# Transformer forward pass: attention, gated linear attention and hybrid compressed-attention layers

A Trainium2 kernel in Tile, and a series of changes to it. Each change is traced through the code, then its result is given.

The kernel runs a stack of mixers and feed-forward blocks over 512 tokens of width 1024; `split_to` turns an fp32 operand into a high and a low part, and `mm3` sums three matmuls into a PSUM bank. Tiles come from tagged pools, such as "mid" with seven slots and the PSUM tag "ps", and Tile places the semaphores from the order in which the code emits reads and writes. That order is steered in Python: `clk` adds up estimated TensorE time, `after` queues a callback with a delay and a tag, `tick` pops what is due, and `ensure` pops until no entry carries a given tag. In `hybrid_mixer`, `attend` pipelines `scores`, `probs` and `values` per unit and calls `fill` at the end of each `turn`. `fill` advances a generator that computes the compressed keys and values (`hidden`) and then the convolution branch (`conv_steps`).

## The inputs

The reference program's inputs, by name, type and shape:

~~~text
x: float32 [1, 512, 1024]
norm_mix_g: float32 [2, 1024]
norm_ffn_g: float32 [2, 1024]
ev_w_in: float32 [1, 1024, 2560]
ev_a_ln_g: float32 [1, 512]
ev_a_ln_b: float32 [1, 512]
ev_a_ws: float32 [1, 8, 128, 128]
ev_a_bs: float32 [1, 8, 128]
ev_q_g: float32 [1, 64]
ev_k_g: float32 [1, 64]
ev_w_out: float32 [1, 1024, 1024]
od_w_in: float32 [1, 1024, 3088]
od_w_a2: float32 [1, 16, 512]
od_b_a: float32 [1, 512]
od_head_g: float32 [1, 256]
od_w_out: float32 [1, 1024, 1024]
ffn_w_gate: float32 [2, 1024, 2816]
ffn_w_up: float32 [2, 1024, 2816]
ffn_conv_w: float32 [2, 3, 2816]
ffn_conv_b: float32 [2, 2816]
ffn_w_down: float32 [2, 2816, 1024]
positions_2: int32 [1, 512]
ffn1_norm_pre_2: float32 [2, 1024]
ffn1_w_gate_2: float32 [2, 1024, 2816]
ffn1_w_up_2: float32 [2, 1024, 2816]
ffn1_w_down_2: float32 [2, 2816, 1024]
ffn1_norm_post_2: float32 [2, 1024]
mix_norm_pre_2: float32 [2, 1024]
w_in_2: float32 [2, 1024, 2840]
cmp_pe_k_2: float32 [2, 32, 64]
cmp_w1_k_2: float32 [2, 2048, 256]
cmp_w2_k_2: float32 [2, 256, 64]
cmp_pe_v_2: float32 [2, 32, 64]
cmp_w1_v_2: float32 [2, 2048, 256]
cmp_w2_v_2: float32 [2, 256, 64]
conv_w_2: float32 [2, 3, 512]
attn_out_norm_2: float32 [2, 512]
conv_out_norm_2: float32 [2, 512]
w_out_2: float32 [2, 1024, 1024]
mix_norm_post_2: float32 [2, 1024]
ffn2_norm_pre_2: float32 [2, 1024]
ffn2_w_gate_2: float32 [2, 1024, 2816]
ffn2_w_up_2: float32 [2, 1024, 2816]
ffn2_w_down_2: float32 [2, 2816, 1024]
ffn2_norm_post_2: float32 [2, 1024]
~~~

## The kernel

This version passes the check below. Parts that the changes do not touch are left out, as marked.

~~~python
from contextlib import ExitStack
import heapq
import math
from itertools import chain
import concourse.bass as bass
import concourse.tile as tile
from concourse import mybir
F32 = mybir.dt.float32
F32R = mybir.dt.float32r
I32 = mybir.dt.int32
AF = mybir.ActivationFunctionType
ALU = mybir.AluOpType
AX = mybir.AxisListType
S = 512
D = 1024
NT = 4
KB = 8
FF = 2816
FB = 22
EPS = 1e-6
def rows(ap, n):
    return bass.AP(tensor=ap.tensor, offset=ap.offset, ap=[[0, 128], [1, n]])
HALF = [slice(0, 512), slice(512, 1024)]
def tok(t):
    return slice(t * 128, t * 128 + 128)
class Core:
    def __init__(self, ctx, tc):
        self.tc, self.nc = tc, tc.nc
        pool = lambda name, **k: ctx.enter_context(tc.tile_pool(name=name, **k))
# ... lines 30 to 38 left out
        self.mhalf = self.const.tile([128, 1], F32, name="mhalf")
        self.nc.vector.memset(self.mhalf, -0.5)
        self.x = [self.res.tile([128, D], F32, name=f"x{t}") for t in range(NT)]
        self.clk, self.seq, self.queue, self.inside = 0.0, 0, [], False
    def after(self, us, fn, tag=None):
        self.seq += 1
        heapq.heappush(self.queue, (self.clk + us, self.seq, tag, fn))
    def pop(self):
        fn = heapq.heappop(self.queue)[3]
        was, self.inside = self.inside, True
        fn()
        self.inside = was
    def tick(self):
        while not self.inside and self.queue and self.queue[0][0] <= self.clk:
            self.pop()
    def ensure(self, tag):
        while any(e[2] == tag for e in self.queue):
            self.pop()
    def flush(self):
        while self.queue:
            self.pop()
    def mm(self, out, a, b, start, stop, us=None, loose=False):
        r = self.nc.tensor.matmul(out, a, b, start=start, stop=stop, skip_group_check=loose)
        n = 1
        for d in b.shape[1:]:
            n *= d
        self.clk += us if us is not None else max(n, 128) * 0.42e-3
        self.tick()
        return r
    def tr(self, out, src):
        self.clk += 0.213
        self.nc.tensor.transpose(out, src, self.ident)
        self.tick()
    def mm3(self, out, a, b, start, stop):
        self.mm(out, a[0], b[0], start, False)
        self.mm(out, a[0], b[1], False, False)
        return self.mm(out, a[1], b[0], False, stop)
    def bank(self, shape=(128, 512)):
        return self.psum.tile(list(shape), F32, name="ps")
    def big(self, shape, dtype=F32, name="big"):
        return self.arena.tile(list(shape), dtype, name=name, tag="big", bufs=4)
    def mid(self, shape, dtype=F32, name="mid"):
        return self.arena.tile(list(shape), dtype, name=name, tag="mid", bufs=7)
    def small(self, n, name="sm"):
        return self.arena.tile([128, n], F32, name=name, tag="sm", bufs=1)
    def load(self, ap, shape):
        raw = self.wraw.tile(list(shape), F32, name="raw")
        self.nc.sync.dma_start(raw, ap)
        return raw
    def split_to(self, hi, lo, src):
        self.nc.scalar.copy(hi, src)
        self.nc.vector.tensor_sub(lo, src, hi.bitcast(F32))
    def piece(self, src):
        hi = self.wsp.tile(list(src.shape), F32R, name="wh")
        lo = self.wsp.tile(list(src.shape), F32R, name="wl")
        self.split_to(hi, lo, src)
        return hi, lo
    def rstd(self, ss, n, w, k=1.0):
        nc = self.nc
        r = self.tiny.tile([128, w], F32, name="rstd")
        nc.vector.tensor_scalar(r, ss, 1.0 / (n * k * k), EPS / (k * k), op0=ALU.mult, op1=ALU.add)
        nc.gpsimd.tensor_tensor(r, r, self.mhalf.to_broadcast([128, w]), op=ALU.pow)
        return r
    def new_xt(self):
        self.xh = self.big([128, KB, S], F32R, "xth")
        self.xl = self.big([128, KB, S], F32R, "xtl")
    def put_x(self, t, b, ps):
        dst = (slice(None), slice(4 * b, 4 * b + 4), tok(t))
        self.split_to(self.xh[dst], self.xl[dst], ps)
    def inv(self, ss, eps):
        nc = self.nc
        m = self.tiny.tile([128, 1], F32, name="rstd")
        nc.vector.tensor_scalar(m, ss[:, 0:1], ss[:, 1:2], eps, op0=ALU.add, op1=ALU.add)
        nc.gpsimd.tensor_tensor(m, m, self.mhalf, op=ALU.pow)
        return m
    def norm_in(self, t, g, wait, put, acc=None):
        nc = self.nc
        x = self.x[t]
        acc = acc or [self.bank() for _ in range(2)]
        xp = self.tmp.tile([128, D], F32, name="xn")
        ss = self.tiny.tile([128, 2], F32, name="ss2")
# ... lines 120 to 124 left out
        dg = self.diag.tile([128, 128], F32, name="dg")
        self.normed = nc.vector.tensor_scalar(dg, self.ident, r, None, op0=ALU.mult).ins
        def pe():
            for b in range(2):
                ps = self.bank((128, 4, 128))
                for j in range(4):
                    self.mm(ps[:, j], xp[:, tok(4 * b + j)], dg, True, True, us=0.213)
                put(t, b, ps)
        self.after(wait, pe, ("xt", t))
    def new_forms(self):
        self.sums = []
        self.raw4 = self.big([128, 4, 4, 256], F32, "raw4")
        self.forms = {}
        for n in ("11", "12", "22", "s1", "s2", "s3", "s4"):
            f = self.mid([128, 2, 4, 256], F32R, "f" + n)
            self.forms[n] = f[:, 0], f[:, 1]
    def put_forms(self, t, b, ps):
# ... lines 142 to 144 left out
        def form(n, src):
            self.split_to(self.forms[n][0][:, :, c], self.forms[n][1][:, :, c], src)
        if t % 2 == 0:
            form(("11", "12")[b], ps)
            nc.scalar.copy(q[b], ps)
        elif b == 0:
            self.a21 = ps
            nc.scalar.copy(q[2], ps)
        else:
            a21 = self.a21
            form("22", ps)
            def sums():
# ... lines 157 to 163 left out
                form("s4", q[1])
            self.sums.append(sums)
    def need_x(self, *ts):
        for t in ts:
            self.ensure(("xt", t))
    def outproj(self, wd, n, part, late, finish, order=None):
        acc = [[self.bank() for _ in range(2)] for _ in range(NT)]
        hs, ws, raw = [], [], None
        def step(t, k):
            for b in range(2):
                self.mm3(acc[t][b], (hs[k][0][:, tok(t)], hs[k][1][:, tok(t)]), ws[k][b], k == 0, k == n - 1)
# ... lines 175 to 184 left out
        for t in range(NT):
            for k in range(n - late, n):
                step(t, k)
            finish(t, acc[t])
    def proj_tok(self, w, c0, n, evac, tok_outer=False):
        ws = []
        for q in range(2):
            raw = self.load(w[q * 512:q * 512 + 512, c0:c0 + n].rearrange("(k p) c -> p k c", p=128), (128, 4, n))
            ws += [self.piece(raw[:, r]) for r in range(4)]
        def step(ps, t, k):
            self.mm3(ps[:, :n], (self.xh[:, k, tok(t)], self.xl[:, k, tok(t)]), ws[k], k == 0, k == KB - 1)
        if tok_outer:
            for t in range(NT):
                self.need_x(t)
                ps = self.bank()
                for k in range(KB):
                    step(ps, t, k)
                    yield
                evac(t, ps)
        else:
            self.need_x(*range(NT))
            ps = [self.bank() for _ in range(NT)]
            for k in range(KB):
                for t in range(NT):
                    step(ps[t], t, k)
                    yield
            for t in range(NT):
                evac(t, ps[t])
    def proj_feat(self, w, c0, n, evac):
        self.need_x(*range(NT))
        raw = self.load(w[:, c0:c0 + n].rearrange("(k p) c -> p k c", p=128), (128, KB, n))
        w2 = [self.piece(raw[:, 4 * q:4 * q + 4]) for q in range(2)]
        ps = self.bank()
        for k in range(KB):
            self.mm3(ps[:n], [w[:, k % 4] for w in w2[k // 4]], (self.xh[:, k], self.xl[:, k]), k == 0, k == KB - 1)
            yield
        evac(ps)
    def ffn(self, wg, wu, wd, finish, conv=None, late=4):
# ... lines 223 to 228 left out
        X = self.forms
        def hp(p):
            return h3[p // 4][:, 2 * (p % 4):2 * (p % 4) + 2]
        def weights(w, p):
# ... lines 233 to 239 left out
            nc.gpsimd.tensor_sub(b21, b11, b21)
            def rest():
                for i, src in ((6, b11), (7, b12), (3, b22)):
                    r[i] = self.piece(src)
            return r, b21, rest
        def prod(bank, c0, form, w, start):
            f = X[form]
            out = bank[:, c0:c0 + 256]
            for k in range(4):
                a, b = (w[0][:, k], w[1][:, k]), (f[0][:, k], f[1][:, k])
                self.mm(out, a[0], b[0], start and k == 0, False, loose=True)
                self.mm(out, a[0], b[1], False, False, loose=True)
                self.mm(out, a[1], b[0], False, k == 3, loose=True)
        todo = [(w, n, p) for p in range(FB // 2) for n, w in ((0, wg), (1, wu))]
        live, ahead = {}, 2
        def quad(d, j, e):
            return d[:, j].rearrange("p (a e c) -> p a e c", a=2, e=2)[:, :, e]
        def half(bank, e):
            return bank[:, 256 * e:256 * e + 256].rearrange("p (a c) -> p a c", a=2)
# ... lines 259 to 268 left out
        def second(m):
            s = live[m]
            s.w[4] = self.piece(s.b21)
            prod(s.c, 256, "22", s.w[4], True)
# ... lines 273 to 285 left out
        def last(m):
# ... lines 287 to 295 left out
            else:
                c = self.tmp.tile([128, 2, S], F32, name="xn")
# ... lines 298 to 322 left out
        def part(f):
            q = jit[f // 2 % 2][:, f % 2]
            self.split_to(q[:, 0], q[:, 1], h3[f // 8][:, f % 8])
            return q[:, 0], q[:, 1]
        self.outproj(wd, FB, part, late, finish)
    def stack_q(self, q2, t, pt):
        nc = self.nc
        for e in range(2):
            src = pt[e * 64:e * 64 + 64]
            nc.scalar.copy(q2[0:64, e::2, tok(t)], src)
            nc.vector.tensor_sub(q2[64:128, e::2, tok(t)], src, q2[0:64, e::2, tok(t)].bitcast(F32))
    def attend(self, units, mask8, srings, prings, depth=3, fill=None, share=0.0):
        nc = self.nc
        ns, np_ = len(srings), len(prings)
        def scores(m, u):
            n = max(256, (u.i + 1) * 128)
            ps = self.bank()
            self.mm(ps[:, :n], u.q, u.kh[:, :n], True, False)
            self.mm(ps[:, :n], u.q, u.kl[:, :n], False, True)
            s = srings[m % ns]
            nm = self.tiny.tile([128, 1], F32, name="nm")
            den = self.tiny.tile([128, 1], F32, name="den")
            m0 = 384 - 128 * u.i
            nc.vector.tensor_tensor_reduce(out=s[:, :n], in0=ps[:, :n], in1=mask8[:, m0:m0 + n], scale=-0.125,
                                           scalar=3e38, op0=ALU.add, op1=ALU.min, accum_out=nm)
            nc.scalar.activation(s[:, :n], s[:, :n], AF.Exp, bias=nm, scale=-1.0, accum_out=den)
            rec = self.tiny.tile([128, 1], F32, name="rec")
            nc.vector.reciprocal(rec, den)
            dg = self.diag.tile([128, 128], F32, name="dg")
            if u.gate is None:
                nc.gpsimd.tensor_scalar(dg, self.ident, rec, None, op0=ALU.mult)
            else:
                nc.gpsimd.tensor_scalar(dg, self.ident, rec, u.gate, op0=ALU.mult, op1=ALU.mult)
            return lambda: probs(m, u, s, dg)
        def probs(m, u, s, dg):
            pt = self.bank()
            for j in range(u.i + 1):
                self.mm(pt[:, tok(j)], s[:, tok(j)], dg, True, True, us=0.213)
            hi, lo = prings[m % np_]
            n = (u.i + 1) * 128
            self.split_to(hi[:, :n], lo[:, :n], pt[:, :n])
            return lambda: values(u, hi, lo)
        def values(u, hi, lo):
            po = u.out()
            dst = po.tile[:64, tok(u.i)]
            with ExitStack() as st:
                if po.last is not None:
                    st.enter_context(self.tc.issue_after(po.last.ins))
                for j in range(u.i + 1):
                    vh, vl = u.v(j)
                    self.mm(dst, vh, hi[:, tok(j)], u.start and j == 0, False, us=0.056)
                    self.mm(dst, vh, lo[:, tok(j)], False, False, us=0.056)
                    po.last = self.mm(dst, vl, hi[:, tok(j)], False, u.stop and j == u.i, us=0.056)
            if u.done is not None:
                u.done()
        s1, s2 = [], []
        def turn():
            if s1:
                s2.append(s1.pop(0)())
            if len(s2) > 1 or not s1:
                s2.pop(0)()
            if fill is not None:
                fill(share)
        for m, u in enumerate(units):
            if u.before is not None:
                u.before()
            s1.append(scores(m, u))
            if len(s1) >= depth:
                turn()
        while s1 or s2:
            turn()
class Finish:
    def __init__(self, k, post=None, scale=1.0, pre=None, out=None, forms=False):
        self.k, self.post, self.scale, self.pre, self.out, self.forms = k, post, scale, pre, out, forms
        self.fresh, self.mix = True, None
    def start(self):
        self.buf = self.k.big([128, 2, D], F32, "gains")
        for e, g in enumerate((self.post, self.pre)):
            if g is not None:
                self.k.nc.sync.dma_start(self.buf[:, e], rows(g, D))
    def __call__(self, t, acc):
# ... lines 404 to 413 left out
        else:
            post = self.buf[:, 0]
            sq = k.tmp.tile([128, D], F32, name="xn")
            ss = k.tiny.tile([128, 2], F32, name="ss2")
# ... lines 418 to 434 left out
    def __init__(self, tile):
        self.tile, self.last = tile, None
class Unit:
    def __init__(self, **k):
        self.gate = self.done = self.before = None
        self.start = self.stop = True
        self.__dict__.update(k)
def go(gen):
    for _ in gen:
        pass
def even_mixer(k, p, late, finish):
# ... lines 446 to 463 left out
    def ev_v(t, ps):
        g = k.tmp.tile([128, 512], F32, name="xn")
        nc.scalar.activation(g, ps, AF.Gelu)
        st = k.tiny.tile([128, 6], F32, name="st")
        mv = k.tiny.tile([128, 2], F32, name="mv")
# ... lines 469 to 487 left out
        def pe():
            pt = k.bank()
            for t in range(NT):
                k.tr(pt[:, tok(t)], ug[:, t, tok(f)])
            nc.scalar.copy(aT[:, f], pt)
# ... lines 493 to 497 left out
    def qk_norm(ps, g, dst):
        p3 = ps.rearrange("p (h c) -> p h c", h=8)
        sq = k.tmp.tile([128, 512], F32, name="xn")
        nc.scalar.activation(sq, ps, AF.Square)
        ss = k.tiny.tile([128, 8], F32, name="ss8")
# ... lines 503 to 506 left out
    def ev_q(t, ps):
        qn = k.tmp.tile([128, 8, 64], F32, name="xn")
        qk_norm(ps, gq, qn)
        def pe():
            pt = k.bank((128, 4, 128))
            for j in range(4):
                k.tr(pt[:, j], qn[:, 2 * j:2 * j + 2])
            k.stack_q(q2, t, pt)
        k.after(4, pe, "q")
# ... lines 516 to 526 left out
    def keys(h):
        kd = k.tmp.tile([128, NT, 2, 64], F32, name="xn")
        nc.gpsimd.tensor_copy(kd, kn[:, :, h].unsqueeze(2).to_broadcast([128, NT, 2, 64]))
        def pe():
            pk = k.bank()
            for t in range(NT):
                k.tr(pk[:, tok(t)], kd[:, t])
            k.split_to(khr[:, h % 4], klr[:, h % 4], pk)
        return pe
    units, kf = [], {}
    for h in range(8):
        po = Bank(None)
        def out(po=po):
            if po.tile is None:
                po.tile = k.bank()
            return po
        def done(po=po, h=h):
            b = (h % 2) * 64
            nc.scalar.copy(oT[b:b + 64, h // 2], po.tile[:64])
# ... lines 546 to 558 left out
    def part(f):
        hh, hl = hs[:, f % 4], hs[:, 4 + f % 4]
        k.split_to(hh, hl, aT[:, f] if f < 4 else oT[:, f - 4])
        return hh, hl
    k.outproj(p["w_out"], 8, part, late, finish)
def gla_mixer(k, p, late, finish):
    nc, tc = k.nc, k.tc
    SC = 128 ** -0.5
    v = k.big([128, NT, D], F32, "v")
    wa = k.tmp.tile([16, 512], F32, name="xn")
# ... lines 569 to 573 left out
    def ev_v(t, ps, c):
        nc.scalar.copy(v[:, t, c:c + 512], ps)
# ... lines 576 to 578 left out
    ga = k.tmp.tile([16, S], F32, name="xn")
    def ev_ga(ps):
        nc.scalar.copy(ga, ps[:16])
        k.after(2, log_a, "ga")
# ... lines 583 to 605 left out
    def exps(h):
        bh = b[:, h].rearrange("p (t c) -> p t c", t=NT)
        d = k.tmp.tile([128, NT, 128], F32, name="xn")
        d2 = k.tmp.tile([128, NT, 128], F32, name="xn")
# ... lines 610 to 616 left out
        nc.gpsimd.tensor_copy(dec[:, h], bh[:, :, 127])
        return d, d2, f, bh
    def ev_q(ps, h):
        d, d2, f, bh = e[h]
        p3 = ps.rearrange("p (t c) -> p t c", t=NT)
        q3 = qt[:, h].rearrange("p (t c) -> p t c", t=NT)
        nc.vector.scalar_tensor_tensor(q3, p3, SC, d, op0=ALU.mult, op1=ALU.mult)
        nc.vector.scalar_tensor_tensor(bh, p3, SC, bh, op0=ALU.mult, op1=ALU.mult)
        k.split_to(qsh[:, h], qsl[:, h], b[:, h])
    def ev_k(ps, h):
        d, d2, f, bh = e[h]
        p3 = ps.rearrange("p (t c) -> p t c", t=NT)
        nc.vector.tensor_mul(kt[:, h].rearrange("p (t c) -> p t c", t=NT), p3, d2)
        nc.vector.tensor_mul(ks[:, h].rearrange("p (t c) -> p t c", t=NT), p3, f)
    for h in range(4):
        e[h] = exps(h)
        go(k.proj_feat(p["w_in"], tok(h).start, 128, lambda ps: ev_q(ps, h)))
        go(k.proj_feat(p["w_in"], 512 + tok(h).start, 128, lambda ps: ev_k(ps, h)))
    rr = k.big([128, 2, NT, 512], F32, "r")
    r = [rr[:, c] for c in range(2)]
    for c in range(2):
        go(k.proj_tok(p["w_in"], 2048 + 512 * c, 512, lambda t, ps: nc.scalar.activation(r[c][:, t], ps, AF.Silu)))
    k.flush()
    H = k.big([128, KB * S], F32R, "H")
    L = k.big([128, KB * S], F32R, "L")
# ... lines 642 to 644 left out
    nc.sync.dma_start(low, p["low"])
    cut = lambda c, n: (H[:, c:c + n], L[:, c:c + n])
    def scores(t):
        ps = k.bank((128, 4, 128))
        for h in range(4):
            k.mm(ps[:, h], kt[:, h, tok(t)], qt[:, h, tok(t)], True, True, us=0.22)
        am = k.tmp.tile([128, 4, 128], F32, name="xn")
        nc.gpsimd.memset(am, 0.0)
        nc.vector.copy_predicated(am, low.bitcast(I32).unsqueeze(1).to_broadcast([128, 4, 128]), ps)
        k.split_to(*[a.rearrange("p (h c) -> p h c", h=4) for a in cut(3072 + 512 * (t % 2), 512)], am)
    def keys(t):
        ps = k.bank()
        for h in range(4):
            k.tr(ps[:, tok(h)], ks[:, h, tok(t)])
        k.split_to(*cut(1024 + 512 * (t % 2), 512), ps)
    def vals(t):
        k.split_to(*cut(0, 1024), v[:, t])
# ... lines 662 to 672 left out
    def outs(t):
        for g in range(2):
            ps = k.bank((128, 2, 256))
            for h in (2 * g, 2 * g + 1):
# ... lines 677 to 679 left out
                if t:
                    k.mm3(o, (qsh[:, h, tok(t)], qsl[:, h, tok(t)]), cut(2048 + 256 * h, 256), False, True)
            y = k.tmp.tile([128, 2, 256], F32, name="xn")
            ss = k.tiny.tile([128, 2], F32, name="ss2")
# ... lines 684 to 692 left out
    def turn(t):
        if not out:
            oh = k.big([128, KB, S], F32R, "oh")
            out["h"] = [oh[:, 0:4], oh[:, 4:8]]
# ... lines 697 to 705 left out
    for t in range(NT):
# ... lines 707 to 715 left out
        if t == NT - 1:
            for j in range(NT):
                turn(j)
    k.outproj(p["w_out"], 8, lambda f: (out["h"][f // 4][:, f % 4], out["l"][:, f]), late, finish)
NCMP = 31
def rope_tables(k, pos, inv_freq):
    nc = k.nc
    c16 = k.const.tile([128, NT, 16], F32, name="c16")
    s16 = k.const.tile([128, NT, 16], F32, name="s16")
    pi = k.tmp.tile([128, NT], I32, name="xn")
# ... lines 726 to 735 left out
    nc.vector.tensor_scalar(q, q, -big, None, op0=ALU.add)
    rest, part = 2 * math.pi, ang
    for bits in (5, 13, 21, None):
        c = rest if bits is None else math.floor(rest * 2.0 ** bits) / 2.0 ** bits
        rest -= c
        nc.vector.scalar_tensor_tensor(r, q, -c, part, op0=ALU.mult, op1=ALU.add)
        part = r
# ... lines 743 to 749 left out
    nc.vector.tensor_copy(c16[:, :, 8:16], c16[:, :, 0:8])
    return c16, s16
def hybrid_mixer(k, p, cs, late, finish):
    nc, tc = k.nc, k.tc
    w_in = p["w_in"]
    c16, s16 = cs
    cst = k.mid([128, 2048], F32, "cst")
    at = [0]
    def cell(*sh):
        n = math.prod(sh)
        c = cst[:, at[0]:at[0] + n]
        at[0] += n
        if len(sh) > 1:
            names = "abcd"[:len(sh)]
            c = c.rearrange(f"p ({' '.join(names)}) -> p {' '.join(names)}", **dict(zip(names, sh)))
        return c
    small = {}
    for n, sh in (("pe", (2, 16)), ("cw", (3, 4)), ("gn", (8,)), ("cm", (NT, NCMP)), ("rv", (1,)), ("causal", (640,))):
        small[n] = cell(*sh)
        nc.sync.dma_start(small[n], p[n])
    causal = small["causal"]
    w2k, w2v = cell(2, 2, 64), cell(2, 64)
    for e in range(2):
        nc.sync.dma_start(w2k[:, :, e], p["w2_k"].rearrange("(c p) d -> p c d", p=128))
    nc.sync.dma_start(w2v, p["w2_v"].rearrange("(c p) d -> p c d", p=128))
    gs, kc, vc, hk = cell(NT, 24), cell(2, 62), cell(2, 64), cell(2, 62)
    rab = cell(2, 8, 16)
    ra, rb = rab[:, 0], rab[:, 1]
    hu = rab.rearrange("p a b c -> p (a b c)")[:, 0:124].rearrange("p (c n) -> p c n", c=2)
    k2 = k.mid([128, 4, S], F32, "k2")
    kkt = k.big([128, 2, 4, S], F32R, "kk")
    vvt = k.mid([128, 2, NT, 2, 128], F32R, "vv")
    kk, vv = (kkt[:, 0], kkt[:, 1]), (vvt[:, 0], vvt[:, 1])
    misc = k.mid([128, 2048], F32, "misc")
    pc = misc[:, 0:1024].rearrange("p (g s) -> p g s", g=2)
    ring = [misc[:, 1024 + 256 * e:1280 + 256 * e] for e in range(4)]
    kds = [z.rearrange("p (g e c) -> p g e c", g=2, e=2) for z in ring]
    scs = [z.rearrange("p (h n) -> p h n", h=8) for z in ring]
    count = [0]
    def rope(x, t, nh):
        a, b = ra[:, :nh], rb[:, :nh]
        g = nc.gpsimd
        bc = lambda z, c0, c1: z[:, t, c0:c1].unsqueeze(1).to_broadcast([128, nh, c1 - c0])
        g.tensor_mul(a, x[:, :, 0:16], bc(c16, 0, 16))
        g.tensor_mul(b[:, :, 0:8], x[:, :, 8:16], bc(s16, 0, 8))
        g.tensor_mul(b[:, :, 8:16], x[:, :, 0:8], bc(s16, 8, 16))
        g.tensor_add(x[:, :, 0:16], a, b)
    def keys(t, src, kind):
        kd = kds[count[0] % 4]
        count[0] += 1
        nc.scalar.copy(kd, src.rearrange("p (g c) -> p g c", g=2).unsqueeze(2).to_broadcast([128, 2, 2, 64]))
        rope(kd.rearrange("p g e c -> p (g e) c"), t, 4)
        def pe():
            ps = k.bank((128, 4, 128))
            for g in range(2):
                k.tr(ps[:, g], kd[:, g])
            k.split_to(kk[0][:, 2 * kind:2 * kind + 2, tok(t)], kk[1][:, 2 * kind:2 * kind + 2, tok(t)],
                       ps[:, :2])
        k.after(3, pe, ("kk", t))
    def ev_b(t, ps):
        cd = k.tmp.tile([128, 4, 2, 64], F32, name="xn")
        nc.scalar.copy(cd, ps[:, 0:256].rearrange("p (g c) -> p g c", g=4).unsqueeze(2).to_broadcast([128, 4, 2, 64]))
        def pe():
            pk = k.bank((128, 4, 128))
            for c in range(4):
                k.tr(pk[:, c], cd[:, c])
            c0 = t * 128
            nc.scalar.copy(k2[0:64, :, c0:c0 + 128], pk[0:64])
            e = 1 if t == 0 else 0
            nc.vector.tensor_copy(k2[64:128, :, c0 + e - 1:c0 + 127], pk[64:128, :, e:])
        k.after(1.5, pe, "k2")
        keys(t, ps[:, 256:384], 0)
        k.split_to(vv[0][:, t, 0], vv[1][:, t, 0], ps[:, 384:512])
    go(k.proj_tok(w_in, 512, 512, ev_b, tok_outer=True))
    flat = {}
    def flats(kind):
        f = k.tmp.tile([128, 16, 2, NCMP], F32, name="xn")
        for g in range(2):
            for u in range(2):
                src = k2[:, 2 * kind + g, 16 * u:496 + 16 * u].rearrange("p (n l e) -> p l n e", n=NCMP, l=8)
                nc.vector.tensor_add(f[:, 8 * u:8 * u + 8, g], src[:, :, :, 0],
                                     small["pe"][:, kind, 8 * u:8 * u + 8].unsqueeze(2).to_broadcast([128, 8, NCMP]))
        dst = k.mid([128, 16, 2, 2 * NCMP], F32R, "flat")
        k.split_to(dst[:, :, 0], dst[:, :, 1], f.rearrange("p l g n -> p l (g n)"))
        flat[kind] = dst
    def flats2():
        k.ensure("k2")
        flats(0)
        flats(1)
    k.after(4, flats2, "fl")
    def ev_c(t, ps):
        keys(t, ps[:, 0:128], 1)
        k.split_to(vv[0][:, t, 1], vv[1][:, t, 1], ps[:, 128:256])
        nc.scalar.activation(gs[:, t], ps[:, 256:280], AF.Exp, scale=-1.0)
        nc.vector.tensor_scalar(gs[:, t], gs[:, t], 1.0, None, op0=ALU.add)
        nc.vector.reciprocal(gs[:, t], gs[:, t])
    go(k.proj_tok(w_in, 1024, 280, ev_c, tok_outer=True))
    def ev_a(t, ps):
        rq = k.tmp.tile([128, 8, 64], F32, name="xn")
        nc.scalar.copy(rq, ps.rearrange("p (h c) -> p h c", h=8))
        def raw():
            pt = k.bank((128, 4, 128))
            for j in range(4):
                k.tr(pt[:, j], rq[:, 2 * j:2 * j + 2])
            nc.scalar.copy(qr[:, :, tok(t)], pt)
            rope(rq, t, 8)
            k.after(3, turned, ("q", t))
        def turned():
            pt = k.bank((128, 4, 128))
            for j in range(4):
                k.tr(pt[:, j], rq[:, 2 * j:2 * j + 2])
            k.stack_q(q2, t, pt)
        k.after(1, raw, ("q", t))
    nc.gpsimd.memset(kc, 0.0)
    def hidden(kind, w1):
        ps = k.bank()
        for q in range(2):
            raw = k.load(w1[q * 1024:q * 1024 + 1024].rearrange("(l p) c -> p l c", p=128), (128, 8, 256))
            for r in range(4):
                w = k.piece(raw[:, 2 * r:2 * r + 2])
                for l in range(2):
                    m = 8 * q + 2 * r + l
                    f = flat[kind][:, m].rearrange("p e c -> p (e c)")
                    k.mm(ps[:124, :256], f, w[0][:, l], m == 0, False)
                    k.mm(ps[:124, :256], f, w[1][:, l], False, m == 15)
                    yield
        h = k.tmp.tile([124, 256], F32, name="xn")
        nc.scalar.copy(h, ps[:124, :256])
        k.after(2, lambda: turned_h(kind, h), "pc")
    def turned_h(kind, h):
        ps = k.bank((128, 2, 2, 62))
        for c in range(2):
            k.clk += 0.21
            nc.tensor.transpose(ps[:, c].rearrange("p e n -> p (e n)"), h[:, tok(c)], k.ident[:124, :124])
        nc.scalar.copy(hk, ps[:, :, 0])
        nc.vector.tensor_add(hk, ps[:, :, 1], hk)
        v = nc.vector
        v.tensor_mul(hu, hk, hk)
        v.tensor_scalar(hu, hu, 0.044715, 1.0, op0=ALU.mult, op1=ALU.add)
        v.tensor_mul(hu, hu, hk)
        nc.scalar.activation(hu, hu, AF.Exp, scale=-2 * (2 / math.pi) ** 0.5)
        v.tensor_scalar(hu, hu, 1.0, None, op0=ALU.add)
        v.reciprocal(hu, hu)
        if kind == 0:
            v.tensor_mul(hk, hk, hu)
        else:
            hv = k.tmp.tile([128, 2, 2, 4, 32], F32, name="xn")
            nc.gpsimd.memset(hv, 0.0)
            for a in range(4):
                v.tensor_mul(hv[:, :, :, a, 0:NCMP], hk.rearrange("p c (g n) -> p c g n", g=2),
                             hu.rearrange("p c (g n) -> p c g n", g=2))
        k.after(7, comp_k if kind == 0 else lambda: comp_v(hv), "pc")
    def comp_k():
        ps = k.bank((128, 2, NCMP))
        for c in range(2):
            k.mm(ps, w2k[:, c], hk[:, c], c == 0, c == 1, us=0.21)
        nc.vector.tensor_copy(kc[0:64, :, 0:NCMP], ps[0:64])
        nc.scalar.copy(kc[64:128, :, NCMP:62], ps[64:128])
        for t in range(NT):
            k.after(2.5 + 2 * t, lambda t=t: comp_scores(t), "pc")
    def comp_v(hv):
        for g in range(2):
            ps = k.bank()
            for c in range(2):
                k.mm(ps[:, :64], hv[:, c, g], w2v[:, c], c == 0, c == 1, us=0.43)
            nc.vector.tensor_copy(vc[:, g], ps[:, :64])
    def comp_scores(t):
        k.ensure(("q", t))
        ps = k.bank((128, 4, 128))
        for j in range(4):
            k.mm(ps[:, j, 0:62], qr[:, j, tok(t)], kc[:, j // 2], True, True, us=0.21)
        sc = scs[t]
        nc.gpsimd.memset(sc[:, :, NCMP:32], 0.0)
        s4 = sc.rearrange("p (j e) n -> p j e n", j=4)[:, :, :, 0:NCMP]
        nc.vector.tensor_add(s4, ps[:, :, 0:62].rearrange("p j (e n) -> p j e n", e=2),
                             small["cm"][:, t].unsqueeze(1).unsqueeze(1).to_broadcast([128, 4, 2, NCMP]))
        s3 = sc[:, :, 0:NCMP]
        mx = k.tiny.tile([128, 8], F32, name="mx")
        nc.vector.reduce_max(mx, s3, axis=AX.X)
        nc.vector.tensor_sub(s3, s3, mx.unsqueeze(2).to_broadcast([128, 8, NCMP]))
        nc.scalar.activation(s3, s3, AF.Exp, scale=0.125)
        den = k.tiny.tile([128, 8], F32, name="den8")
        nc.vector.reduce_sum(den, s3, axis=AX.X)
        nc.vector.reciprocal(den, den)
        nc.vector.tensor_mul(den, den, gs[:, t].rearrange("p (h b) -> p h b", b=3)[:, :, 0])
        if t == 0:
            nc.vector.tensor_scalar(den, den, small["rv"], None, op0=ALU.mult)
        nc.vector.tensor_mul(s3, s3, den.unsqueeze(2).to_broadcast([128, 8, NCMP]))
        def turn():
            ps = k.bank((128, 2, 128))
            for g in range(2):
                k.tr(ps[:, g], sc[:, 4 * g:4 * g + 4])
            nc.scalar.copy(pc[:, :, tok(t)], ps)
        k.after(6, turn, "pc")
    q2 = k.big([128, 8, S], F32R, "q2")
    qr = k.mid([128, 4, S], F32, "qr")
    go(k.proj_tok(w_in, 0, 512, ev_a, tok_outer=True))
    k.ensure("fl")
    def others():
        yield from hidden(0, p["w1_k"])
        yield from hidden(1, p["w1_v"])
        yield from conv_steps(k, p, small["cw"], small["gn"], w_in)
    rest = others()
    def fill(us):
        end = k.clk + us
        while k.clk < end:
            if next(rest, 0) is None:
                continue
            break
    p["sq"] = misc[:, 1536:2048]
    oT = k.mid([128, 4, S], F32, "oT")
    oq = misc[:, 1024:1536]
    pr = k.mid([128, 4, S], F32R, "pr")
    sr = k.mid([128, 4, S], F32, "sr")
    units, early = [], []
    for h in range(8):
        g, b = h // 4, (h % 2) * 64
        po = Bank(None)
        def out(po=po):
            if po.tile is None:
                po.tile = k.bank()
            return po
        def comp(ps, start, h=h, g=g):
            a = 32 * (h % 4)
            k.mm(ps[:64], vc[a:a + 32, g], pc[a:a + 32, g], start, True, us=0.86)
        def done(po=po, h=h, b=b, comp=comp):
            dst = oT[b:b + 64, h // 2]
            if h < 2:
                nc.scalar.copy(dst, po.tile[:64])
                early.append((dst, comp))
                return
            k.ensure("pc")
            while early:
                ps = k.bank()
                o, c = early.pop()
                c(ps, True)
                nc.vector.tensor_add(o, ps[:64], o)
                if not early:
                    squares(k, oq, oT[:, 0], True)
            with tc.issue_after(po.last.ins):
                comp(po.tile, False)
            nc.scalar.copy(dst, po.tile[:64])
            if h % 2:
                squares(k, oq, oT[:, h // 2], False)
        for i in range(NT):
            for kind in range(2):
                u = Unit(q=q2[:, h, tok(i)], kh=kk[0][:, 2 * kind + g], kl=kk[1][:, 2 * kind + g], i=i, out=out,
                         gate=gs[:, i, 3 * h + 1 + kind:3 * h + 2 + kind], start=False, stop=False,
                         v=lambda j, kind=kind, g=g: tuple(z[:, j, kind, g * 64:g * 64 + 64] for z in vv))
                if i == 0 and kind == 0:
                    u.start = True
                if h == 0 and kind == 0:
                    u.before = lambda i=i: [k.ensure(z) for z in (("q", i), ("kk", i), ("kk", max(i, 1)))]
                if i == NT - 1 and kind == 1:
                    u.stop, u.done = h < 2, done
                units.append(u)
    k.attend(units, causal, [sr[:, j] for j in range(4)], [(pr[:, 2 * j], pr[:, 2 * j + 1]) for j in range(2)],
             fill=fill, share=1.2)
    go(rest)
    k.flush()
    hs = k.big([128, 4, 2, S], F32R, "hs")
    ss = k.bank()
    for t in range(NT):
        k.mm(ss[:, t:t + 1], oq[:, tok(t)], k.ones, True, True, us=0.06)
    finish.mix = p["yc"], k.rstd(ss[:, 0:NT], 512, NT)
    def part(f):
        gained(k, hs[:, f], oT[:, f], small["gn"][:, f:f + 1])
        return hs[:, f, 0], hs[:, f, 1]
    k.outproj(p["w_out"], 4, part, late, finish)
def gained(k, dst, src, g):
    k.nc.scalar.activation(dst[:, 0], src, AF.Copy, scale=g)
    k.nc.vector.scalar_tensor_tensor(dst[:, 1], src, g, dst[:, 0].bitcast(F32), op0=ALU.mult, op1=ALU.subtract)
def squares(k, acc, src, first):
    if first:
        k.nc.scalar.activation(acc, src, AF.Square)
    else:
        sq = k.tmp.tile([128, S], F32, name="xn")
        k.nc.scalar.activation(sq, src, AF.Square)
        k.nc.gpsimd.tensor_add(acc, acc, sq)
def conv_steps(k, p, cw, gn, w_in):
    nc = k.nc
    cv = k.mid([128, 4, S], F32, "cv")
    for f in range(4):
        keep = {}
        def ev(ps, n):
            keep[n] = ps
        yield from k.proj_feat(w_in, 1816 + 128 * f, 128, lambda ps: ev(ps, "c"))
        u = k.tmp.tile([128, S], F32, name="xn")
        nc.scalar.copy(u, keep["c"])
        yield from k.proj_feat(w_in, 2328 + 128 * f, 128, lambda ps: ev(ps, "x"))
        nc.vector.tensor_mul(u, keep["x"], u)
        y = cv[:, f]
        nc.scalar.activation(y, u, AF.Copy, scale=cw[:, 2, f:f + 1])
        for j in (1, 2):
            nc.vector.scalar_tensor_tensor(y[:, j:], u[:, :S - j], cw[:, 2 - j, f:f + 1], y[:, j:],
                                           op0=ALU.mult, op1=ALU.add)
        yield from k.proj_feat(w_in, 1304 + 128 * f, 128, lambda ps: ev(ps, "b"))
        nc.vector.tensor_mul(y, keep["b"], y)
        for e in ((), (0, 1), (2,), (3,))[f]:
            squares(k, p["sq"], cv[:, e], e == 0)
    yc = p["yc"] = k.big([128, NT, D], F32, "yc")
    hc = k.big([128, 4, 2, S], F32R, "hc")
    ws, rs = [], []
    for e in range(2):
        raw = k.load(p["w_out"][512 + 256 * e:768 + 256 * e].rearrange("(k p) c -> p k c", p=128), (128, 2, D))
        ws += [[k.piece(raw[:, j, HALF[b]]) for b in range(2)] for j in range(2)]
    for f in range(4):
        gained(k, hc[:, f], cv[:, f], gn[:, 4 + f:5 + f])
    def norm():
        ss = k.bank()
        for t in range(NT):
            k.mm(ss[:, t:t + 1], p["sq"][:, tok(t)], k.ones, True, True, us=0.06)
        rs.append(k.rstd(ss[:, 0:NT], 512, NT))
    k.after(3, norm, "cn")
    for t in range(NT):
        for b in range(2):
            ps = k.bank()
            for f in range(4):
                k.mm3(ps, (hc[:, f, 0, tok(t)], hc[:, f, 1, tok(t)]), ws[f][b], f == 0, f == 3)
                yield
            k.ensure("cn")
            nc.scalar.activation(yc[:, t, HALF[b]], ps, AF.Copy, scale=rs[0][:, t:t + 1])
LATE = 4
DEPTH = 2
FFN_N = ("w_gate", "w_up", "w_down")
def program(tc, a, out):
    with ExitStack() as ctx:
# ... lines 1077 to 1080 left out
        k.ident = k.const.tile([128, 128], F32, name="ident")
        nc.sync.dma_start(k.ident, a["ident"])
        k.ones = k.const.tile([128, 1], F32, name="ones")
# ... lines 1084 to 1089 left out
        for l in range(DEPTH):
            fin = Finish(k, pre=a["norm_ffn_g"][l], forms=True)
            if l % 2 == 0:
                p = {n: a["ev_" + n] for n in ("w_in", "ln_g", "ln_b", "wsT", "bsT", "q_g", "k_g", "w_out")}
                p.update(mask8=a["mask8"], low=a["low"])
                even_mixer(k, p, LATE, fin)
            else:
                p = {n: a["od_" + n] for n in ("w_in", "w_a2", "ba", "head_g", "w_out")}
                p.update(low=a["low"])
                gla_mixer(k, p, LATE, fin)
            pre = a["norm_mix_g"][l + 1] if l + 1 < DEPTH else a["ffn1_norm_pre_2"][0]
            k.ffn(*[a["ffn_" + n][l] for n in FFN_N], Finish(k, pre=pre, forms=l + 1 == DEPTH), conv=a["ffn_conv"][l], late=LATE)
        cs = rope_tables(k, a["positions_2"], a["inv_freq"])
        for l in range(DEPTH):
            k.ffn(*[a[f"ffn1_{n}_2"][l] for n in FFN_N],
                  Finish(k, post=a["ffn1_norm_post_2"][l], scale=0.5, pre=a["mix_norm_pre_2"][l]), late=LATE)
            p = {n: a[m][l] for n, m in (("w_in", "w_in_2"), ("w1_k", "cmp_w1_k_2"), ("w2_k", "cmp_w2_k_2"),
                                         ("w1_v", "cmp_w1_v_2"), ("w2_v", "cmp_w2_v_2"), ("w_out", "w_out_2"),
                                         ("pe", "pe_2"), ("cw", "cw_2"), ("gn", "gn_2"))}
            p.update(cm=a["cm"], rv=a["rv"], causal=a["causal"])
            hybrid_mixer(k, p, cs, LATE,
                         Finish(k, post=a["mix_norm_post_2"][l], pre=a["ffn2_norm_pre_2"][l], forms=True))
            last = l + 1 == DEPTH
            k.ffn(*[a[f"ffn2_{n}_2"][l] for n in FFN_N],
                  Finish(k, post=a["ffn2_norm_post_2"][l], scale=0.5, out=out if last else None,
                         pre=None if last else a["ffn1_norm_pre_2"][l + 1], forms=True), late=LATE)
        k.flush()
def arrays(i):
    import numpy as np
    i = {n: np.asarray(v) for n, v in i.items()}
    a = {n: i[n] for n in ("norm_mix_g", "norm_ffn_g", "ffn_w_gate", "ffn_w_up", "ffn_w_down", "positions_2",
# ... lines 1121 to 1124 left out
    a["x"] = i["x"][0]
    for n, m in (("w_in", "w_in"), ("ln_g", "a_ln_g"), ("ln_b", "a_ln_b"), ("q_g", "q_g"), ("k_g", "k_g"),
                 ("w_out", "w_out")):
        a["ev_" + n] = i["ev_" + m][0]
    a["ev_wsT"] = i["ev_a_ws"][0].transpose(2, 0, 1)
    a["ev_bsT"] = i["ev_a_bs"][0].T
    for n in ("w_in", "w_a2", "head_g", "w_out"):
        a["od_" + n] = i["od_" + n][0]
    a["od_ba"] = i["od_b_a"][0].reshape(4, 128).T
# ... lines 1134 to 1150 left out
    a["inv_freq"] = np.float32(500000.0) ** (-np.arange(8, dtype=np.float32) * np.float32(2.0) / np.float32(16))
    return {n: np.ascontiguousarray(v) for n, v in a.items()}
def kernel(**inputs):
    import concourse.bacc as _bacc
    from concourse.bass_utils import run_bass_kernel_spmd as _run
    nc = _bacc.Bacc("TRN2", target_bir_lowering=False, num_devices=1)
    feed, a = {}, {}
    for n, v in arrays(inputs).items():
        feed[f"in_{n}_dram"] = v
        a[n] = nc.dram_tensor(f"in_{n}_dram", v.shape, mybir.dt.from_np(v.dtype), kind="ExternalInput").ap()
    out = nc.dram_tensor("out_0_dram", (1, S, D), F32, kind="ExternalOutput").ap()
    with tile.TileContext(nc, schedule_with_timeline_sim=True) as tc:
        program(tc, a, out[0])
    r = _run(nc, [feed], core_ids=[0])
    return r.results[0]["out_0_dram"]
~~~

## The check

Each version is built for the chip and then run in the instruction-level simulator with its race detector on. The run must end, and the outputs must be finite and agree with the reference within bounds. A version can fail by a data race (a PSUM bank conflict among them), a semaphore race, a deadlock, NaN or inf, wrong values, a read of memory that it has not written, or a refusal by the build. The simulator fills memory that was never written with NaN and refuses most reads of bytes that still belong to an earlier tile. Tile gives a tile its slot at its first write; tiles of one tag take their slots in the order in which the code first writes them, while other ready work may be reordered; a deadlock over slots is found when the kernel is built.

## Change 1, to the kernel above

~~~diff
--- before.py
+++ after.py
@@ -772,10 +772,11 @@
     for e in range(2):
         nc.sync.dma_start(w2k[:, :, e], p["w2_k"].rearrange("(c p) d -> p c d", p=128))
     nc.sync.dma_start(w2v, p["w2_v"].rearrange("(c p) d -> p c d", p=128))
-    gs, kc, vc, hk = cell(NT, 24), cell(2, 62), cell(2, 64), cell(2, 62)
+    gs, kc, vc, hk0 = cell(NT, 24), cell(2, 62), cell(2, 64), cell(2, 62)
     rab = cell(2, 8, 16)
     ra, rb = rab[:, 0], rab[:, 1]
-    hu = rab.rearrange("p a b c -> p (a b c)")[:, 0:124].rearrange("p (c n) -> p c n", c=2)
+    hu, hk1 = [rab.rearrange("p a b c -> p (a b c)")[:, n:n + 124].rearrange("p (c n) -> p c n", c=2)
+               for n in (0, 124)]
     k2 = k.mid([128, 4, S], F32, "k2")
     kkt = k.big([128, 2, 4, S], F32R, "kk")
     vvt = k.mid([128, 2, NT, 2, 128], F32R, "vv")
@@ -875,8 +876,9 @@
                     yield
         h = k.tmp.tile([124, 256], F32, name="xn")
         nc.scalar.copy(h, ps[:124, :256])
-        k.after(2, lambda: turned_h(kind, h), "pc")
+        k.after(4, lambda: turned_h(kind, h), "pc")
     def turned_h(kind, h):
+        hk = (hk0, hk1)[kind]
         ps = k.bank((128, 2, 2, 62))
         for c in range(2):
             k.clk += 0.21
@@ -902,7 +904,7 @@
     def comp_k():
         ps = k.bank((128, 2, NCMP))
         for c in range(2):
-            k.mm(ps, w2k[:, c], hk[:, c], c == 0, c == 1, us=0.21)
+            k.mm(ps, w2k[:, c], hk0[:, c], c == 0, c == 1, us=0.21)
         nc.vector.tensor_copy(kc[0:64, :, 0:NCMP], ps[0:64])
         nc.scalar.copy(kc[64:128, :, NCMP:62], ps[64:128])
         for t in range(NT):
@@ -946,9 +948,12 @@
     go(k.proj_tok(w_in, 0, 512, ev_a, tok_outer=True))
     k.ensure("fl")
     def others():
+        conv = conv_steps(k, p, small["cw"], small["gn"], w_in)
+        for _ in range(16):
+            yield next(conv)
         yield from hidden(0, p["w1_k"])
         yield from hidden(1, p["w1_v"])
-        yield from conv_steps(k, p, small["cw"], small["gn"], w_in)
+        yield from conv
     rest = others()
     def fill(us):
         end = k.clk + us
~~~

The change gives each `turned_h` call its own `hk` buffer, with `hk1` inside `rab`, delays that call, and runs sixteen `conv_steps` steps before `hidden`. Two things are to be checked: whether `pr` can get a "mid" slot without waiting on a `flat` tile whose readers need a bank first written after `po`, and whether no `rope` write to `rab` falls between the writes and reads of `hk1`.

`pr` carries the tag "mid", which has `bufs=7`. `scores` writes `sr` first, into the slot that `k2` gave up after `flats`; `cst`, `vv`, `misc`, both `flat` tiles and `qr` hold the other six. `probs(0)` writes `pr` in the first `turn`, when none is free. `cst`, `vv`, `misc` and `sr` serve later units, and `qr` is read by `comp_scores`, which follows `hidden(0)`. Only `hidden`'s matmuls release a `flat`.

All banks share the tag "ps". One `conv_steps` step is three 512-column matmuls, 0.645 on `clk`, so `fill(1.2)` takes at most two and the sixteen need eight calls. The second `turn` already runs `values(0)`, the first write of `po`. `hidden`'s bank stands behind it. `po` waits for `pr`, `pr` for a `flat` slot, `flat` for `hidden`'s matmuls, and these for a bank behind `po`: the circle is closed.

The last `rope` sits in `raw` for `t = 3`, which `u.before` forces out ahead of the seventh unit, before `hidden` starts. `hk1` is safe, but the build deadlocks.

Verdict: it deadlocks.

Result: the version deadlocked.

~~~text
DeadlockException: Deadlock detected!
Tile pr_16315 (needed by I-16352, InstTensorCopy from kernel.py::89) is waiting for a slot of tag 'mid' of pool 'arena' (bufs=7); all of that tag's slots are held by cst_15636, flat_15964, flat_15972, misc_15649, qr_16102, sr_16316, vv_15648.
Tile raw_16907 (needed by I-16908, InstDMACopy from kernel.py::86) is waiting for a slot of tag 'raw' (without tag= or offset=, a tile's tag is its name) of pool 'wraw' (bufs=2); all of that tag's slots are held by raw_16772, raw_16829.
Tile wh_16782 (needed by I-16784, InstTensorCopy from kernel.py::89) is waiting for a slot of tag 'wh' (without tag= or offset=, a tile's tag is its name) of pool 'wsp' (bufs=11); all of that tag's slots are held by wh_16496, wh_16500, wh_16643, wh_16651, wh_16678, wh_16686, wh_16696, wh_16723, wh_16731, wh_16739, wh_16774.
[cut]
~~~

## Change 2, to the kernel above

~~~diff
--- before.py
+++ after.py
@@ -943,13 +943,14 @@
         k.after(6, turn, "pc")
     q2 = k.big([128, 8, S], F32R, "q2")
     qr = k.mid([128, 4, S], F32, "qr")
-    go(k.proj_tok(w_in, 0, 512, ev_a, tok_outer=True))
-    k.ensure("fl")
-    def others():
-        yield from hidden(0, p["w1_k"])
-        yield from hidden(1, p["w1_v"])
-        yield from conv_steps(k, p, small["cw"], small["gn"], w_in)
-    rest = others()
+    comp = iter(())
+    for n, _ in enumerate(k.proj_tok(w_in, 0, 512, ev_a, tok_outer=True)):
+        if n == 8:
+            k.ensure("fl")
+            comp = chain(hidden(0, p["w1_k"]), hidden(1, p["w1_v"]))
+        next(comp, 0), next(comp, 0)
+    go(comp)
+    rest = conv_steps(k, p, small["cw"], small["gn"], w_in)
     def fill(us):
         end = k.clk + us
         while k.clk < end:
@@ -961,7 +962,7 @@
     oq = misc[:, 1024:1536]
     pr = k.mid([128, 4, S], F32R, "pr")
     sr = k.mid([128, 4, S], F32, "sr")
-    units, early = [], []
+    units, dones = [], []
     for h in range(8):
         g, b = h // 4, (h % 2) * 64
         po = Bank(None)
@@ -969,28 +970,19 @@
             if po.tile is None:
                 po.tile = k.bank()
             return po
-        def comp(ps, start, h=h, g=g):
+        def done(po=po, h=h, g=g, b=b):
             a = 32 * (h % 4)
-            k.mm(ps[:64], vc[a:a + 32, g], pc[a:a + 32, g], start, True, us=0.86)
-        def done(po=po, h=h, b=b, comp=comp):
-            dst = oT[b:b + 64, h // 2]
-            if h < 2:
-                nc.scalar.copy(dst, po.tile[:64])
-                early.append((dst, comp))
-                return
-            k.ensure("pc")
-            while early:
-                ps = k.bank()
-                o, c = early.pop()
-                c(ps, True)
-                nc.vector.tensor_add(o, ps[:64], o)
-                if not early:
-                    squares(k, oq, oT[:, 0], True)
             with tc.issue_after(po.last.ins):
-                comp(po.tile, False)
-            nc.scalar.copy(dst, po.tile[:64])
+                k.mm(po.tile[:64], vc[a:a + 32, g], pc[a:a + 32, g], False, True, us=0.86)
+            nc.scalar.copy(oT[b:b + 64, h // 2], po.tile[:64])
             if h % 2:
-                squares(k, oq, oT[:, h // 2], False)
+                squares(k, oq, oT[:, h // 2], h == 1)
+        def both(last=done, h=h):
+            dones.append(last)
+            if h % 2:
+                k.ensure("pc")
+                while dones:
+                    dones.pop(0)()
         for i in range(NT):
             for kind in range(2):
                 u = Unit(q=q2[:, h, tok(i)], kh=kk[0][:, 2 * kind + g], kl=kk[1][:, 2 * kind + g], i=i, out=out,
@@ -1001,7 +993,7 @@
                 if h == 0 and kind == 0:
                     u.before = lambda i=i: [k.ensure(z) for z in (("q", i), ("kk", i), ("kk", max(i, 1)))]
                 if i == NT - 1 and kind == 1:
-                    u.stop, u.done = h < 2, done
+                    u.done = both
                 units.append(u)
     k.attend(units, causal, [sr[:, j] for j in range(4)], [(pr[:, 2 * j], pr[:, 2 * j + 1]) for j in range(2)],
              fill=fill, share=1.2)
~~~

The change interleaves both `hidden` generators with the query projection, leaves only `conv_steps` for `fill`, and finishes heads in pairs after `k.ensure("pc")`. Two things are to be checked: whether the "wh" and "wl" slots hold `hidden`'s pieces beside the eight that `proj_tok` keeps live, and whether each `comp_scores(t)` runs only after `ev_a(t)` has queued the work that writes `qr` for that `t`.

`proj_tok` makes its eight pieces up front and reads them until the last token block. `hidden` adds one piece per two steps and is done with it after four matmuls, so one pair beyond the eight carries it. Slots do not change the order in which the code emits work, on which the second place turns.

`ev_a(3)` is called only after `n = 31`. `comp` starts at `n = 8` with two steps per `n`, so `hidden(0)` ends on the seventeenth `next`, at `n = 16`. On `clk` counted from there, `turned_h(0)` starts at 2.03, `comp_k` ends at 10.07, and `comp_scores(3)` is due 8.5 later, at 18.57. Before `ev_a(3)`, `clk` passes 20.3: 9.68 from fifteen projection steps, 3.44 from `hidden(1)`, 3.41 from `raw` and `turned` of two blocks, 1.26 from `turned_h` and `comp_k`, 2.52 from three `comp_scores`.

`tick` therefore pops `comp_scores(3)` during `n = 29`. `k.ensure(("q", t))` finds no entry and returns, and the matmuls read `qr[:, j, tok(t)]` for block 3, columns that `raw` writes only later.

Verdict: it reads memory that it has not written, or goes out of bounds.

Result: the version read memory that it had not written, or went out of bounds.

~~~text
RuntimeError: Attempt to read data for sbuf tensor qr_16102 (id: 2071) accessed memory that's potentially conflicting with
  - jit_14735 (line 81, 
~~~

## Change 3, to the kernel above

This one passes the check and is taken as given; later changes start from it.

~~~diff
--- before.py
+++ after.py
@@ -899,14 +899,20 @@
                 v.tensor_mul(hv[:, :, :, a, 0:NCMP], hk.rearrange("p c (g n) -> p c g n", g=2),
                              hu.rearrange("p c (g n) -> p c g n", g=2))
         k.after(7, comp_k if kind == 0 else lambda: comp_v(hv), "pc")
+    comp_done = []
     def comp_k():
         ps = k.bank((128, 2, NCMP))
         for c in range(2):
             k.mm(ps, w2k[:, c], hk[:, c], c == 0, c == 1, us=0.21)
         nc.vector.tensor_copy(kc[0:64, :, 0:NCMP], ps[0:64])
         nc.scalar.copy(kc[64:128, :, NCMP:62], ps[64:128])
+        comp_done.append(0)
+    def comp_all():
+        if not comp_done:
+            k.after(2, comp_all, "pc")
+            return
         for t in range(NT):
-            k.after(2.5 + 2 * t, lambda t=t: comp_scores(t), "pc")
+            k.after(2 * t, lambda t=t: comp_scores(t), "pc")
     def comp_v(hv):
         for g in range(2):
             ps = k.bank()
@@ -943,13 +949,15 @@
         k.after(6, turn, "pc")
     q2 = k.big([128, 8, S], F32R, "q2")
     qr = k.mid([128, 4, S], F32, "qr")
-    go(k.proj_tok(w_in, 0, 512, ev_a, tok_outer=True))
-    k.ensure("fl")
-    def others():
-        yield from hidden(0, p["w1_k"])
-        yield from hidden(1, p["w1_v"])
-        yield from conv_steps(k, p, small["cw"], small["gn"], w_in)
-    rest = others()
+    comp = iter(())
+    for n, _ in enumerate(k.proj_tok(w_in, 0, 512, ev_a, tok_outer=True)):
+        if n == 8:
+            k.ensure("fl")
+            comp = chain(hidden(0, p["w1_k"]), hidden(1, p["w1_v"]))
+        next(comp, 0), next(comp, 0)
+    go(comp)
+    k.after(2.5, comp_all, "pc")
+    rest = conv_steps(k, p, small["cw"], small["gn"], w_in)
     def fill(us):
         end = k.clk + us
         while k.clk < end:
@@ -961,7 +969,7 @@
     oq = misc[:, 1024:1536]
     pr = k.mid([128, 4, S], F32R, "pr")
     sr = k.mid([128, 4, S], F32, "sr")
-    units, early = [], []
+    units, dones = [], []
     for h in range(8):
         g, b = h // 4, (h % 2) * 64
         po = Bank(None)
@@ -969,28 +977,19 @@
             if po.tile is None:
                 po.tile = k.bank()
             return po
-        def comp(ps, start, h=h, g=g):
+        def done(po=po, h=h, g=g, b=b):
             a = 32 * (h % 4)
-            k.mm(ps[:64], vc[a:a + 32, g], pc[a:a + 32, g], start, True, us=0.86)
-        def done(po=po, h=h, b=b, comp=comp):
-            dst = oT[b:b + 64, h // 2]
-            if h < 2:
-                nc.scalar.copy(dst, po.tile[:64])
-                early.append((dst, comp))
-                return
-            k.ensure("pc")
-            while early:
-                ps = k.bank()
-                o, c = early.pop()
-                c(ps, True)
-                nc.vector.tensor_add(o, ps[:64], o)
-                if not early:
-                    squares(k, oq, oT[:, 0], True)
             with tc.issue_after(po.last.ins):
-                comp(po.tile, False)
-            nc.scalar.copy(dst, po.tile[:64])
+                k.mm(po.tile[:64], vc[a:a + 32, g], pc[a:a + 32, g], False, True, us=0.86)
+            nc.scalar.copy(oT[b:b + 64, h // 2], po.tile[:64])
             if h % 2:
-                squares(k, oq, oT[:, h // 2], False)
+                squares(k, oq, oT[:, h // 2], h == 1)
+        def both(last=done, h=h):
+            dones.append(last)
+            if h % 2:
+                k.ensure("pc")
+                while dones:
+                    dones.pop(0)()
         for i in range(NT):
             for kind in range(2):
                 u = Unit(q=q2[:, h, tok(i)], kh=kk[0][:, 2 * kind + g], kl=kk[1][:, 2 * kind + g], i=i, out=out,
@@ -1001,7 +1000,7 @@
                 if h == 0 and kind == 0:
                     u.before = lambda i=i: [k.ensure(z) for z in (("q", i), ("kk", i), ("kk", max(i, 1)))]
                 if i == NT - 1 and kind == 1:
-                    u.stop, u.done = h < 2, done
+                    u.done = both
                 units.append(u)
     k.attend(units, causal, [sr[:, j] for j in range(4)], [(pr[:, 2 * j], pr[:, 2 * j + 1]) for j in range(2)],
              fill=fill, share=1.2)
~~~

## Change 4, on top of change 3

~~~diff
--- before.py
+++ after.py
@@ -956,7 +956,6 @@
             comp = chain(hidden(0, p["w1_k"]), hidden(1, p["w1_v"]))
         next(comp, 0), next(comp, 0)
     go(comp)
-    k.after(2.5, comp_all, "pc")
     rest = conv_steps(k, p, small["cw"], small["gn"], w_in)
     def fill(us):
         end = k.clk + us
~~~

The change removes the line that queues `comp_all` under the tag "pc" once the `hidden` generators are exhausted. Two things are to be checked: whether `k.ensure("pc")` in `both` still implies that `comp_v` has written `vc`, and whether `comp_scores` and its `turn` are still queued by some path, so that every column of `pc` is written before the matmul in `done` reads it.

After `go(comp)` both generators are exhausted, so `hidden(1)` has queued `turned_h` under "pc", and that call queues `comp_v` under "pc" in turn. `ensure` loops while any entry carries the tag. When `both` passes `k.ensure("pc")` at head 1, `comp_v` has copied `vc[:, g]` for both groups, so the first place holds.

`comp_scores` is queued only inside `comp_all`. In the version it starts from, `comp_all` is queued by the deleted line and by its own requeue, which needs a first call. `comp_k` now queues nothing; it writes `kc` and appends to `comp_done`. So no `comp_scores(t)` is queued, and neither is its `turn`, whose `nc.scalar.copy(pc[:, :, tok(t)], ps)` is the only write of `pc`.

`pc` is `misc[:, 0:1024]`. `misc` gets its slot from the `kds` writes in `keys`, which touch columns 1024 to 2047 only. The seven tiles of `new_forms` have already used every "mid" slot, so the lower columns are still an earlier tile's bytes. `done` for head 0 then reads `pc[a:a + 32, g]` with `a = 0`: 512 columns that `misc` never wrote.

Verdict: it reads memory that it has not written, or goes out of bounds.

Result: the version read memory that it had not written, or went out of bounds.

~~~text
RuntimeError: Attempt to read data for sbuf tensor misc_15649 (id: 2025) accessed memory that's potentially conflicting with
  - fs2_11664 (line 81, 
~~~
